# A change to a kernel

A Trainium2 kernel in raw Bass. Each change is traced through the code before it is run; then its result is given, and at the end why.

## The inputs

From the reference program:

~~~python
D_MODEL = 1024
BATCH = 1
SEQ = 512
DEPTH = 2
DEC_BATCH = 1
DEC_SEQ = 64
PAST_LEN = 128
CHUNK = 64
Q_BLOCK = 128
DSA_Q_BLOCK = 32
NORM_EPS = 1e-6
SUBLN_EPS = 1e-5
N_EVEN = (DEPTH + 1) // 2
N_ODD = DEPTH // 2
MLA_HEADS = 8
MLA_NOPE = 128
MLA_ROPE = 64
MLA_V = 128
Q_LORA = 384
KV_LORA = 256
ROPE_THETA = 10000.0
MLA_SCALE = (MLA_NOPE + MLA_ROPE) ** -0.5
DIFF_HEADS = 8
DIFF_DIM = 64
DIFF_SCALE = DIFF_DIM ** -0.5
DIFF_QK = DIFF_HEADS * 2 * DIFF_DIM
DSA_HEADS = 8
DSA_DIM = 128
DSA_W = DSA_HEADS * DSA_DIM
DSA_SCALE = DSA_DIM ** -0.5
IDX_HEADS = 8
IDX_DIM = 64
IDX_SCALE = IDX_DIM ** -0.5 * IDX_HEADS ** -0.5
DSA_TOPK = 256
NUM_BUCKETS = 32
MAX_DISTANCE = 128
REL_HEADS = 8
D_FF = -(-8 * D_MODEL // (3 * 256)) * 256
IN_EVEN = Q_LORA + KV_LORA + MLA_ROPE + 3 * DIFF_QK
SPLIT_EVEN = [Q_LORA, Q_LORA + KV_LORA, Q_LORA + KV_LORA + MLA_ROPE,
              Q_LORA + KV_LORA + MLA_ROPE + DIFF_QK, Q_LORA + KV_LORA + MLA_ROPE + 2 * DIFF_QK]
~~~

The reference program's inputs, by name, type and shape:

~~~text
x_prompt: float32 [1, 512, 1024]
x_sample: float32 [1, 64, 1024]
cache_mla_ckv: float32 [1, 1, 128, 256]
cache_mla_kpe: float32 [1, 1, 128, 64]
cache_diff_k: float32 [1, 1, 128, 8, 128]
cache_diff_v: float32 [1, 1, 128, 8, 128]
cache_dsa_k: float32 [1, 1, 128, 8, 128]
cache_dsa_v: float32 [1, 1, 128, 8, 128]
cache_dsa_kidx: float32 [1, 1, 128, 64]
g_attn_even: float32 [1, 1024]
w_in_even: float32 [1, 1024, 3776]
g_q_lora: float32 [1, 384]
w_q_up: float32 [1, 384, 1536]
g_kv_lora: float32 [1, 256]
w_kv_up: float32 [1, 256, 2048]
lambda_q1: float32 [1, 64]
lambda_k1: float32 [1, 64]
lambda_q2: float32 [1, 64]
lambda_k2: float32 [1, 64]
g_diff_subln: float32 [1, 128]
w_out_even: float32 [1, 2048, 1024]
g_attn_odd: float32 [1, 1024]
w_in_odd: float32 [1, 1024, 3656]
w_out_odd: float32 [1, 1024, 1024]
rel_bias_table: float32 [32, 8]
g_ffn: float32 [2, 1024]
w_gate: float32 [2, 1024, 2816]
w_up: float32 [2, 1024, 2816]
w_down: float32 [2, 2816, 1024]
g_final: float32 [1024]
~~~

## The kernel

This version passes the check below. Parts that the changes do not touch are left out, as marked.

~~~python
import math
from contextlib import ExitStack
import numpy as np
import concourse.bass as bass
from concourse import mybir
F32 = mybir.dt.float32
F32R = mybir.dt.float32r
BF16 = mybir.dt.bfloat16
ALU = mybir.AluOpType
ACT = mybir.ActivationFunctionType
P = 128
D = 1024
DT = D // P
SEQ, DEC, PAST = 512, 64, 128
CHUNK = 64
NT = SEQ + DEC
HALF = NT // 2
NK = NT + PAST
KHALF = NK // 2
QT = SEQ // P
TOK_TILES = QT + 1
NORM_EPS, SUBLN_EPS = 1e-6, 1e-5
HEADS = 8
# ... lines 24 to 43 left out
EVEN_LAT = Q_LORA + KV_LORA + ROPE
ODD_IDX = 3 * HEADS * HD
UNIT = 8 * P
SLOTS_SHARED, SLOTS_ALL = 3, 4
AHEAD = 2
XPARTS = 4
SQUARE, QUADRANTS = 32, P // 32
BIG = -1.0e30
TAKEN = -3.0e38
BIAS_W = SEQ + DEC + PAST
REL = SEQ + P
class Order:
    def __init__(self):
        self.names = []
        self.index = {}
    def add(self, *name):
        self.index[name] = len(self.names)
        self.names.append(name)
    def at(self, *name):
        return self.index[name]
    def made(self, *name):
        return self.index[name] + 1
# ... lines 66 to 77 left out
    first = 0 if h < 16 else 16
# ... lines 79 to 82 left out
        return [p + s - 6]
    return [h - 1] if last_of_layer(h) and kind_of(h) == "diff" and s == 7 else []
LAST_TILES = {0: 4, 2: 5, 4: 6, 5: 7}
# ... lines 86 to 91 stand in the diff
    return 2 if kind_of(g) == "mla" else 3
def k_job_slot(g):
    return 4 if kind_of(g) == "mla" else 5
# ... lines 95 to 100 left out
    first = 0 if h < 16 else 16
# ... lines 102 to 180 left out
def build(nc, a, outs, scratch):
    units, acc, tr, sc, jobs = Order(), Order(), Order(), Order(), Order()
# ... lines 183 to 227 left out
    def plan_attention(h):
# ... lines 229 to 233 left out
        for s in range(SLOTS):
            finished = []
            c = share(h, s)
# ... lines 237 to 243 stand in the diff
            if (h, s) == (17, 0):
                tr.add("p", 16, QT)
            if s == 1:
                tr.add("v", h)
                tr.add("v5", h)
                if h % 16:
                    group("pv", h - 1, use=SHORT)
# ... lines 251 to 531 left out
    for place, last_begun, used in begins:
# ... lines 533 to 537 left out
    for i, name in enumerate(units.names):
        if name[0] == "g" and name[2] == 0 or name[0] == "u" and name[2] == 0:
            assert splits[name] == [units.names[i + AHEAD]]
        if name[0] == "d":
            place = ("ahead", *name[1:]) if name[3] < AHEAD else ("d", *name[1:3], name[3] - AHEAD)
# ... lines 543 to 548 left out
    with ctx:
# ... lines 550 to 553 left out
        def size(shape, dt):
            n = int(np.prod(shape[1:])) * (2 if dt == BF16 else 4)
            return (n + 31) // 32 * 32
# ... lines 557 to 560 left out
        def overlay(start, *specs):
            out = []
            for name, shape, dt in specs:
                out.append(at(name, shape, dt, start))
                start += size(shape, dt)
            return out, start
# ... lines 567 to 574 left out
        own = nc.sbuf_usable_end // 32 * 32 - 3 * size([P, UNIT], F32)
# ... lines 576 to 580 left out
        sq_off = cursor[0]
# ... lines 582 to 595 left out
        PTh, PTl = sb("PTh", [P, QT, SEQ], F32R), sb("PTl", [P, QT, SEQ], F32R)
# ... lines 597 to 605 left out
        PR, SX = (PR0, PR1), (SX0, SX1)
# ... lines 607 to 610 left out
        YQ, YK, YV = sb("YQ", [P, NT]), sb("YK", [P, NK]), sb("YV", [P, NK])
# ... lines 612 to 617 left out
        KF, KC = sb("KF", [P, NT // SQUARE, SQUARE]), sb("KC", [P, HD])
        extras = cursor[0]
        (KPEh, KPLE), end = overlay(extras, ("KPEh", [P, NK], F32R), ("KPLE", [P, NK], F32R))
        (KPLO,), e = overlay(keys_off, ("KPLO", [P, NK], F32R))
        assert e <= cursor[0]
        KPL = (KPLE, KPLO)
        (MH0, MH1), end2 = overlay(extras, ("MH0", [P, BIAS_W], F32), ("MH1", [P, BIAS_W], F32))
        MH = (MH0, MH1)
        extras2 = max(end, end2)
        (QGh, QGl, CKh, CKl), end = overlay(
            extras2, ("QGh", [P, QLT, NT], F32R), ("QGl", [P, QLT, NT], F32R),
            ("CKh", [P, KLT, NK], F32R), ("CKl", [P, KLT, NK], F32R))
        (QPE, QPO), e = overlay(sq_off, ("QPE", [P, NT], F32R), ("QPO", [P, NT], F32R))
        QP = (QPE, QPO)
        (SEL, WIDX, TOP8, COUNT), end3 = overlay(
            extras2, ("SEL", [P, 3 * P + 2 * P + 4 * P + 192], BF16), ("WIDX", [P, TOK_TILES, HEADS], F32),
            ("TOP8", [P, 2, 8], F32), ("COUNT", [P, 4], F32))
# ... lines 635 to 640 stand in the diff
        assert e <= mix_off
        (XT,), e = overlay(arena, ("XT", [P, TOK_TILES, D], F32))
        assert e <= second
        (GR, OH, VROW, TAB), e = overlay(
            extras2, ("GR", [NG, P], F32), ("OH", [BUCKETS, REL], F32), ("VROW", [HEADS, REL], F32),
            ("TAB", [BUCKETS, HEADS], F32))
        (LV,), e = overlay(e, ("LV", [P, 4, DIFF_DIM], F32))
        (YL, SQL), e = overlay(arena, ("YL", [P, QLT + KLT, NT], F32), ("SQL", [P, QLT + KLT, NT], F32))
        assert e <= mix_off
        (CKF, CCK), end5 = overlay(mix_off, ("CKF", [P, TOK_TILES, KV_LORA + ROPE], F32), ("CCK", [P, KV_LORA + P], F32))
        assert end5 <= mix_off + 2 * size([P, 2, NT], F32)
        (KIF, KIC, KIh, KIl), e = overlay(
            arena, ("KIF", [P, TOK_TILES, IDX_DIM + HEADS], F32), ("KIC", [P, P], F32),
            ("KIh", [P, NK], F32R), ("KIl", [P, NK], F32R))
        assert e <= arena + 2 * size([P, QT, SEQ], F32)
        (G, U, TC, HX), e = overlay(
            shared, ("G", [P, 2, NT], F32), ("U", [P, 2, NT], F32), ("TC", [P, 3, HALF], F32), ("HX", [P, HALF], F32))
        (HH, T23, T4), end6 = overlay(
            e, ("HH", [P, 2 * KEPT, 2, NT], F32R), ("T23", [P, KEPT, 2, NT], F32R), ("T4", [P, KEPT, 2, HALF], F32R))
        (XD,), _ = overlay(e + 2 * size([P, 2, NT], F32), ("XD", [P, 2, 4, HALF], F32))
        (XF,), e2 = overlay(e + 4 * size([P, 2, NT], F32), ("XF", [P, DT, NT], F32))
        assert e2 <= end6
# ... lines 663 to 673 left out
        S, T = [SS[:, 0:512], SS[:, 512:1024]], [TT[:, 0:512], TT[:, 512:1024]]
        BANKS = S + T
        PAIRS = ACC + [SS, TT]
        def sem(name):
            return ctx.enter_context(nc.semaphore(name))
        raw_in = [sem(f"raw_in{i}") for i in range(SLOTS_ALL)]
        w_hi, w_lo, w_lo_pool = sem("w_hi"), sem("w_lo"), sem("w_lo_pool")
        acc_done, acc_free = sem("acc_done"), sem("acc_free")
        t_done, t_free = sem("t_done"), sem("t_free")
        s_done, s_free = sem("s_done"), sem("s_free")
        job_hi, job_lo = sem("job_hi"), sem("job_lo")
        pe_hi, pe_lo = sem("pe_hi"), sem("pe_lo")
        x_in = [sem(f"x_in{i}") for i in range(XPARTS)]
        id_in, g_in, c_in, b_in, lam_in, rope_in, cc_in = (
            sem(n) for n in ("id_in", "g_in", "c_in", "b_in", "lam_in", "rope_in", "cc_in"))
        x_turned, x_taken, kp_done, kp_taken = (sem(n) for n in ("x_turned", "x_taken", "kp_done", "kp_taken"))
        qg_hi, v_st, v_ld = sem("qg_hi"), sem("v_st"), sem("v_ld")
        corners = sem("corners")
        bias_in, kc_in, kc_pool, vc_in = [sem(f"bias_in{i}") for i in range(2)], sem("kc_in"), sem("kc_pool"), sem("vc_in")
        kf_out, vf_out, lat_out, kif_out, y_out = (sem(n) for n in ("kf_out", "vf_out", "lat_out", "kif_out", "y_out"))
        keys_made = sem("keys_made")
        chain = sem("dve_chain")
        y_made = sem("y_made")
        Y_MADE = {"q": 1, "k": 2, "v": 3}
        tail_out, tail_hi, tail_lo = sem("tail_out"), sem("tail_hi"), sem("tail_lo")
        setup_c, setup_d = sem("setup_c"), sem("setup_d")
        xg_hi, xg_lo, sq_done, sacc = sem("xg_hi"), sem("xg_lo"), sem("sq_done"), sem("sacc")
        sum_done, sum_read, inv_done, rt_done, rows_done, rstd_done = (
            sem(n) for n in ("sum_done", "sum_read", "inv_done", "rt_done", "rows_done", "rstd_done"))
# ... lines 703 to 708 stand in the diff
        prod_done, copy_done, sum_made, mix_made = (sem(n) for n in ("prod_done", "copy_done", "sum_made", "mix_made"))
        s7_hi, s7_lo, x_added, d_scaled = sem("s7_hi"), sem("s7_lo"), sem("x_added"), sem("d_scaled")
        xf_done, xd_made, tb_hi, tb_lo = (
            sem(n) for n in ("xf_done", "xd_made", "tb_hi", "tb_lo"))
        sg_done, h_out, h_hi, h_lo = (sem(n) for n in ("sg_done", "h_out", "h_hi", "h_lo"))
        h_sum, ht_hi, ht_lo, x_scaled, x_pool = (sem(n) for n in ("h_sum", "ht_hi", "ht_lo", "x_scaled", "x_pool"))
        y_done, y_root, y_rstd = sem("y_done"), sem("y_root"), sem("y_rstd")
        x_first, sq_first, sacc_first, y_first = sem("x_first"), sem("sq_first"), sem("sacc_first"), sem("y_first")
        y_taken = [sem(f"y_taken{c}") for c in range(2)]
        lam_dot, lam_exp, lat_ready, lat_inverse, lat_root, rb_recip = (
            sem(n) for n in ("lam_dot", "lam_exp", "lat_ready", "lat_inverse", "lat_root", "rb_recip"))
# ... lines 720 to 723 left out
        def stored_keys(n):
            return 16 * 2 * QUADRANTS * n
# ... lines 726 to 749 left out
        def step_of(h, t):
            return h * TOK_TILES + t
        def maps(h):
            return 2 if kind_of(h) == "diff" else 1
        def probs_made(h, t):
            n = step_of(h, t) + 1
            return (p_mixed, n - HEADS * TOK_TILES) if kind_of(h) == "diff" else (p_scaled, n)
# ... lines 757 to 780 left out
        def _(sp):
# ... lines 782 to 784 left out
            def unit_loads(name):
# ... lines 786 to 800 left out
                if w in ("q", "k", "v") and kind_of(g) != "mla":
                    src, first = (w_even, EVEN_LAT) if kind_of(g) == "diff" else (w_odd, 0)
# ... lines 803 to 807 left out
                if w == "wo":
                    src = a["w_out_even"][0] if g < 16 else a["w_out_odd"][0]
# ... lines 810 to 816 left out
            def load_unit(*name):
# ... lines 818 to 825 left out
                if name[0] == "pe":
                    wq = a["w_q_up"][0]
                    half = ROPE // 2
                    for k in range(QLT):
                        rows = wq[k * P:(k + 1) * P, :].rearrange("p (h c) -> p h c", c=HD + ROPE)
                        pe = rows[:, name[1]:name[1] + 2, HD:HD + ROPE]
                        dst = raw[:, k * P:(k + 1) * P].rearrange("p (h c) -> p h c", h=2)
                        dsw = raw[:, (QLT + k) * P:(QLT + k + 1) * P].rearrange("p (h c) -> p h c", h=2)
                        sp.dma_start(dst, pe).then_inc(loaded, 16)
# ... lines 835 to 837 left out
                for off, n, src in unit_loads(name):
                    sp.dma_start(raw_view(name, off, n), src).then_inc(loaded, 16)
# ... lines 840 to 860 left out
            sp.dma_start(scratch["bias"][:, :, 0:REL],
                         bass.AP(scratch["vrow"].tensor, 0, [[REL, HEADS], [0, P], [1, REL]])).then_inc(v_ld, 16)
# ... lines 863 to 865 left out
            def store_keys(g):
                sp.wait_ge(keys_made, g - HEADS + 1)
                dst = ("diff_k", "dsa_k")[kind_of(g) == "dsa"]
                c = slice((g % HEADS) * HD, (g % HEADS + 1) * HD)
                for name, b0, b1 in (("_prompt", 0, SEQ // SQUARE), ("_sample", SEQ // SQUARE, NT // SQUARE)):
                    tokens = outs[dst + name][:, c].rearrange("(b t) (q d) -> q t b d", t=SQUARE, d=SQUARE)
                    for q in range(QUADRANTS):
                        sp.dma_start(tokens[q], KF[q * SQUARE:(q + 1) * SQUARE, b0:b1, :]).then_inc(kf_out, 16)
                sp.wait_ge(t_free, tr.made("v5", g))
# ... lines 875 to 880 stand in the diff
                        load_unit(*name)
            def load_cached_keys(g):
                sp.wait_ge(t_done, tr.made("kc", g - 1))
                src = a["cache_diff_k"] if kind_of(g) == "diff" else a["cache_dsa_k"]
                sp.dma_start(KC[:, :], src[0, 0, :, g % HEADS, :]).then_inc(kc_in, 16)
            def attention(h):
                x = next_head(h)
                for s in range(SLOTS):
                    if s == 2 and h not in (7, 16) and x is not None and kind_of(x) != "mla":
                        load_cached_keys(x)
# ... lines 891 to 896 stand in the diff
                    sources = [tiles(w[layer], 0, DT, f * P, P) for w in (a["w_gate"], a["w_up"])]
                    n = DT
# ... lines 899 to 902 left out
                for w, src in zip("GU", sources):
# ... lines 904 to 911 left out
                    sp.dma_start(RAW[slot][:, 0:n * P].rearrange("p (k m) -> p k m", k=n), src).then_inc(raw_in[slot], 16)
# ... lines 913 to 951 left out
            for t in range(TOK_TILES):
                for taken in y_taken:
                    sp.wait_ge(taken, t + 1)
                dst = outs["y_prompt"][t * P:(t + 1) * P, :] if t < QT else outs["y_sample"]
                sp.dma_start(dst, YT[0:rows_of(t), t, :]).then_inc(y_out, 16)
# ... lines 957 to 1060 left out
        FIRST, SECOND = slice(0, HALF), slice(HALF, NT)
# ... lines 1062 to 1098 left out
        def _(pe):
# ... lines 1100 to 1257 left out
            def cached_keys_turned(g):
                out = rotate_to_tokens(("kc", g))
                pe.wait_ge(*cached_keys_in(g))
                pe.transpose(out[:, 0:P], KC[:, :], IDN[:, :]).then_inc(t_done, 1)
            def values_to_tokens(h):
# ... lines 1263 to 1269 left out
                ins.then_inc(t_done, 1)
# ... lines 1271 to 1274 left out
                ins.then_inc(t_done, 1)
            def head_scores(h, t):
# ... lines 1277 to 1295 left out
                else:
# ... lines 1297 to 1305 left out
                    if kind == "dsa" and t > 0:
                        first, n = sel_cols(t)
                        if h == 16:
                            pe.wait_ge(sel_done, IDX_TILES.index(t) + 1)
                        if t < QT:
                            masks = [(slice(0, w), IDB[:, 0:r], SEL[:, first:first + n])]
                        else:
                            if h == 16:
                                pe.wait_ge(setup_c, 9)
                            masks = [(slice(0, DEC), IDB[:, 0:r], SEL[:, first + PAST:first + n]),
                                    (slice(DEC, w), IDB[:, 0:r], SEL[:, first:first + PAST])]
                    for i, (left, right) in enumerate(products):
                        ins = pe.matmul(out[0:r, 0:w], left, right, start=(i == 0), stop=(i == len(products) - 1))
                        if i == 0:
                            for cols, mask_left, mask_right in masks:
                                pe.matmul(out[0:r, cols], mask_left, mask_right, start=False, stop=False)
                    ins.then_inc(s_done, 1)
            def turn_probs(h, t):
                out = rotate_to_tokens(("p", h, t))
                pe.wait_ge(*probs_made(h, t))
                p = PR[0][:, step_of(h, t) % 2, :]
# ... lines 1327 to 1330 left out
                    for j in range(2):
                        ins = pe.transpose(out[:, j * P:(j + 1) * P], p[:, j * DEC:j * DEC + P], IDN[:, :])
                ins.then_inc(t_done, 1)
# ... lines 1334 to 1339 stand in the diff
                        pe.matmul(out[:, j * P:SEQ], v[:, j, :], p[:, j, j * P:SEQ],
                                  start=(j == 0 and part == 0), stop=(j == QT - 1 and part == 2), skip_group_check=True)
                for j, tile in enumerate((TOK_TILES - 1, TOK_TILES)):
                    pe.matmul(out[:, SEQ:NT + DEC], Vh[:, tile, :], PS[:, j, :, :].rearrange("p a q -> p (a q)"),
                              start=(j == 0), stop=False, skip_group_check=True)
                    ins = pe.matmul(out[:, SEQ:NT], Vl[:, tile, :], PS[:, j, 0, :], start=False, stop=(j == 1),
# ... lines 1346 to 1363 left out
            def first_half(p, m, low):
                out = pair(acc.at("wo", p, m)) if low else open_pair("wo", p, m)
                wh, wl = unit_ready("wo", p, m // 4)
                cols = slice((m % 4) * P, (m % 4 + 1) * P)
# ... lines 1368 to 1375 left out
            def second_half(p, m, low, b):
                wh, wl = unit_ready("wo", p, m // 4)
                out, cols = pair(acc.at("wo", p, m)), slice(4 * P + (m % 4) * P, 4 * P + (m % 4 + 1) * P)
# ... lines 1379 to 1384 left out
                for left in (wh,) if low else (wh, wl):
                    right = (MIXl if low else MIXh)[:, 1, b * HALF:(b + 1) * HALF]
                    ins = pe.matmul(out[:, 512 * b:512 * b + HALF], left[:, cols], right, start=False, stop=low)
                if low and b:
                    ins.then_inc(acc_done, 1)
            def attention(h):
                g, x = prepared_in(h), next_head(h)
                for s in range(SLOTS):
# ... lines 1393 to 1398 left out
                        latents_to_tokens(EARLY_LATS, TOK_TILES)
                    if (h, s) == (17, 0):
# ... lines 1401 to 1407 stand in the diff
                        if h % 16:
                            weighted_values(h - 1)
# ... lines 1410 to 1442 left out
            def seven_product(what, layer, j):
# ... lines 1444 to 1463 left out
                for k in range(count):
# ... lines 1465 to 1474 left out
                    else:
                        cols = slice(right[1] * HALF, (right[1] + 1) * HALF)
# ... lines 1477 to 1755 left out
        def _(act):
# ... lines 1757 to 1777 left out
            def job(*name):
                src, hi, _ = job_of(name)
# ... lines 1780 to 1787 left out
                act.activation(hi, src, ACT.Copy).then_inc(job_hi, 1)
            def x_tile(m, norm, gcol, x_made):
                act.wait_ge(*x_made)
                if norm < 4:
                    act.activation(XGh[:, m, :], X[:, m, :], ACT.Copy, scale=GV[:, gcol + m:gcol + m + 1]).then_inc(xg_hi, 1)
# ... lines 1793 to 1822 left out
            def query_latent_hi(i):
                if i == 0:
                    act.wait_ge(v_st, 16)
                act.activation(QGh[:, i, :], YL[:, i, :], ACT.Copy, scale=GV[:, GQ + i:GQ + i + 1]).then_inc(qg_hi, 1)
# ... lines 1827 to 1844 left out
            act.wait_ge(t_done, tr.made("cc"))
            out = T[tr.at("cc") % 2]
            act.activation(CKh[:, :, NT:NK], out[:, 0:KLT * P].rearrange("p (i c) -> p i c", i=KLT), ACT.Copy)
            act.activation(KPEh[:, NT:NK], out[:, KLT * P:(KLT + 1) * P], ACT.Copy).then_inc(pt_hi, 1)
# ... lines 1849 to 1851 left out
            def cached_keys_hi(g):
                act.wait_ge(t_done, tr.made("kc", g))
                if g:
                    act.wait_ge(s_done, last_s(g - 1))
                act.activation(Kh[:, NT:NK], T[tr.at("kc", g) % 2][:, 0:P], ACT.Copy).then_inc(pt_hi, 1)
            def exponents(h, t):
# ... lines 1858 to 1864 stand in the diff
                    act.wait_ge(s_free, sc.made("s", h, t, m))
                    act.activation(PR[m][0:r, n % 2, 0:w], SX[m][0:r, 0:w], ACT.Exp, bias=STAT[0:r, n % 2, m:m + 1],
                                   scale=-1.0, accum_out=STAT[0:r, n % 2, 4 + m:5 + m]).then_inc(exp_done, 1)
            def scale_probs(h, t):
                r, w, par = rows_of(t), keys_of(t), step_of(h, t) % 2
                act.wait_ge(sum_inverse, step_of(h, t) + 1)
                p0 = PR[0][0:r, par, 0:w]
                act.activation(p0, p0, ACT.Copy, scale=STAT[0:r, par, 6:7]).then_inc(p_scaled, 1)
            def turned_hi(h, t):
                out = T[tr.at("p", h, t) % 2]
                act.wait_ge(t_done, tr.made("p", h, t))
                if h:
                    act.wait_ge(acc_done, acc.made("pv", h - 1))
                if t < QT:
                    act.activation(PTh[:, 0:t + 1, t * P:(t + 1) * P],
# ... lines 1880 to 1885 stand in the diff
                    act.wait_ge(acc_done, acc.made("bs", h - 1))
                act.activation(SQ[:, :], BO[:, h % 2, :], ACT.Square).then_inc(b_sq, 1)
            def b_root(h):
# ... lines 1889 to 1891 left out
            def attention(h):
                g, x, p = prepared_in(h), next_head(h), finished_pair(h)
                for s in range(SLOTS):
                    c = share(h, s)
                    if s == 5 and h != 15:
                        for b in rows_in(h, 6) + rows_in(h, 7):
# ... lines 1898 to 1905 stand in the diff
                        take_first_values()
                    if h == 1 and s == 4:
                        job("k", g)
# ... lines 1909 to 1948 left out
                        cached_keys_hi(x)
                    if (h, s) != (16, 2):
# ... lines 1951 to 1956 stand in the diff
                if p is not None and kind_of(p) == "diff":
                    job("o", p)
                    job("o", p + 1)
            def take_first_values():
                act.wait_ge(t_done, tr.made("v", 16))
                act.wait_ge(vf_out, 16 * 2 * 8)
                act.wait_ge(t_free, tr.made("kc", 16))
                act.activation(VF[:, 0:QT, :], T[tr.at("v", 16) % 2][:, :].rearrange("p (t d) -> p t d", t=QT),
                               ACT.Copy).then_inc(t_free, 1)
                out = T[tr.at("v5", 16) % 2]
                act.wait_ge(t_done, tr.made("v5", 16))
                act.activation(VF[0:DEC, QT, :], out[0:DEC, 0:P], ACT.Copy).then_inc(t_free, 1)
            def take_projection(what):
                before = {"q": ("v", 16), "k": ("q", 17), "v": ("k", 17)}[what]
                dst = {"q": YQ[:, :], "k": raw_keys(17)[:, 0:NT], "v": raw_values(17)[:, 0:NT]}[what]
# ... lines 1972 to 1975 left out
                act.activation(two(dst), halves(pair(acc.at(what, 17))), ACT.Copy,
                               scale=DSA_SCALE / DIFF_SCALE if what == "q" else 1.0).then_inc(acc_free, 1)
            def last_output_hi(h):
                src, hi, _ = job_of(("o", h))
                act.wait_ge(tail_out, tails(h))
                act.wait_ge(*job_room(("o", h)))
                act.activation(hi[:, 0:HALF], src[:, 0:HALF], ACT.Copy).then_inc(tail_hi, 1)
                act.wait_ge(*job_source(("o", h)))
                act.activation(hi[:, HALF:NT], src[:, HALF:NT], ACT.Copy).then_inc(job_hi, 1)
# ... lines 1985 to 1995 left out
            def seven_copy(what, layer, j):
                act.wait_ge(prod_done, prods.made({"t1": "P1", "t2": "P6", "t3": "P7", "u1": "P4"}[what], layer, j))
                if what == "u1":
                    act.wait_ge(*u_free(layer, j, False))
                    dst = U[:, j % 2, FIRST]
                else:
                    dst = TC[:, int(what[1]) - 1, :]
                    if j:
                        act.wait_ge(sum_made, sums.made({"t1": "c11", "t2": "c12", "t3": "c22"}[what], layer, j - 1))
                act.activation(dst, sum_bank(j), ACT.Copy).then_inc(copy_done, 1)
            def seven_high(what, layer, j):
                w = block_width(j)
                if what in ("WG", "A22"):
                    raw = "G" if what == "WG" else "U"
                    act.wait_ge(raw_in[slot_of[raw, layer, j]], raw_value[raw, layer, j])
                    src = raw_both(layer, j) if what == "WG" else raw_blocks(layer, j)[3]
                else:
                    act.wait_ge(mix_made, mixes.made("S2" if what == "S12" else what, layer, j))
                    src = mixed(what, w)
# ... lines 2015 to 2020 left out
                act.activation(blocks_of(layer, what, w)[0], src, ACT.Copy).then_inc(s7_hi, 1)
# ... lines 2022 to 2267 left out
        def _(dve):
# ... lines 2269 to 2400 left out
            def write_projection(g, what):
# ... lines 2402 to 2427 left out
                else:
                    dst = {"q": YQ[:, :], "k": raw_keys(g)[:, 0:NT], "v": raw_values(g)[:, 0:NT]}[what]
# ... lines 2430 to 2435 left out
            def rotated_even_lo(g):
                dve.wait_ge(pe_hi, g + 1)
                dve.tensor_tensor(QPE[ROPE:P, :], rotated(g)[0:ROPE, :], QPE[0:ROPE, :].bitcast(F32),
                                  ALU.subtract).then_inc(pe_lo, 1)
            def rotated_odd_lo(g):
                dve.wait_ge(pe_hi, g + 2)
                dve.tensor_tensor(QPO[0:ROPE, :], rotated(g)[ROPE:P, :], QPO[ROPE:P, :].bitcast(F32),
                                  ALU.subtract).then_inc(pe_lo, 1)
# ... lines 2444 to 2446 left out
            def cached_keys_lo(g):
                dve.wait_ge(pt_hi, turned.made("kc", g))
                dve.tensor_tensor(Kl[:, NT:NK], T[tr.at("kc", g) % 2][:, 0:P], Kh[:, NT:NK].bitcast(F32),
                                  ALU.subtract).then_inc(t_free, 1)
# ... lines 2451 to 2460 left out
            def take_values(h):
                dve.wait_ge(t_done, tr.made("v", h))
# ... lines 2463 to 2468 left out
                dve.wait_ge(t_done, tr.made("v5", h))
# ... lines 2470 to 2473 left out
            def row_maxima(h, t):
# ... lines 2475 to 2482 left out
                for m in range(maps(h)):
                    name = ("s", h, t, m)
                    src = S[s_bank[name]]
# ... lines 2486 to 2490 left out
                    if kind == "mla" and t == QT:
                        ins = dve.tensor_scalar(SX[m][0:r, 0:w], src[0:r, 0:w], -scale, None, ALU.mult, ALU.min, least)
                    else:
                        bias = (MASK if kind == "mla" else MH[h % 2])[0:r, SEQ - w:SEQ] if t < QT else MH[h % 2][0:r, SEQ:BIAS_W]
                        ins = dve.tensor_tensor_reduce(SX[m][0:r, 0:w], src[0:r, 0:w], bias, -scale, 3.4e38, ALU.add, ALU.min,
                                                       least)
                    ins.then_inc(s_free, 1)
            def invert_sums(h, t):
                r, par, n = rows_of(t), step_of(h, t) % 2, step_of(h, t)
# ... lines 2500 to 2504 left out
            def mix_maps(h, t):
                r, w, par = rows_of(t), keys_of(t), step_of(h, t) % 2
                dve.wait_ge(p_scaled, step_of(h, t) + 1)
# ... lines 2508 to 2513 stand in the diff
                if t < QT:
                    dve.tensor_tensor(PTl[:, 0:t + 1, t * P:(t + 1) * P], out[:, 0:(t + 1) * P].rearrange("p (j q) -> p j q", q=P),
                                      PTh[:, 0:t + 1, t * P:(t + 1) * P].bitcast(F32), ALU.subtract).then_inc(t_free, 1)
                else:
                    dve.tensor_tensor(PS[:, :, 1, :], sample_probs(out), PS[:, :, 0, :].bitcast(F32), ALU.subtract).then_inc(t_free, 1)
            def take_output(h):
                dve.wait_ge(acc_done, acc.made("pv", h))
                if h % 16 >= 2:
                    dve.wait_ge(job_lo, jobs.made("o", h - 2))
                out = pair(acc.at("pv", h))
                link(dve.tensor_copy(BO[:, h % 2, :], out[:, 0:NT]))
                dve.tensor_tensor(BO[:, h % 2, SEQ:NT], out[:, NT:NT + DEC], BO[:, h % 2, SEQ:NT], ALU.add).then_inc(acc_free, 1)
# ... lines 2526 to 2563 left out
            def attention(h):
                g, x, p = prepared_in(h), next_head(h), finished_pair(h)
                for s in range(SLOTS):
                    c = share(h, s)
                    if kind_of(h) == "diff" and 1 <= s < 1 + TOK_TILES:
# ... lines 2569 to 2574 stand in the diff
                            write_selection(LATE_TILES)
                            take_keys(h)
                    if (h, s) == (17, 1):
                        take_keys(h)
                    if s == 1 and h != 16:
                        take_values(h)
                    if keys_early(h, s):
# ... lines 2582 to 2588 stand in the diff
                    if (h, s) == (15, 3):
                        evacuate(("wo", *out_tile(h, s)), add_to_x(out_tile(h, s)[1]))
                    if h == 16 and s == 4:
# ... lines 2592 to 2634 left out
            def last_output(h):
                out = pair(acc.at("pv", h))
                dve.wait_ge(acc_done, acc.made("pv", h))
# ... lines 2638 to 2640 left out
                dve.tensor_tensor(BO[:, h % 2, SEQ:NT], out[:, NT:NT + DEC], BO[:, h % 2, SEQ:NT], ALU.add).then_inc(acc_free, 1)
# ... lines 2642 to 2690 left out
            def seven_low(what, layer, j):
# ... lines 2692 to 2694 left out
                if what == "WG":
                    src = raw_both(layer, j)
                elif what == "A22":
                    src = raw_blocks(layer, j)[3]
                else:
                    src = mixed(what, w)
# ... lines 2701 to 2969 left out
            def take_result(t):
                r = rows_of(t)
                dve.wait_ge(t_done, tr.made("y", t, 0))
# ... lines 2973 to 2994 left out
        def _(pool):
            def begin(*place):
                for name in splits[place]:
                    if by_pool(name):
                        slot, n = slot_of[name], unit_cols[name]
                        pool.wait_ge(w_hi, units.made(*name))
                        pool.tensor_tensor(WL[slot][:, 0:n], RAW[slot][:, 0:n], WH[slot][:, 0:n].bitcast(F32),
                                           ALU.subtract).then_inc(w_lo_pool, 1)
            def job(*name):
# ... lines 3004 to 3009 stand in the diff
                    if norm in (2, 4) and m + AHEAD < DT - AHEAD:
                        begin("d", norm // 2 - 1, LAST_PART, m + AHEAD)
# ... lines 3012 to 3031 left out
            pool.memset(MASK[0:CHUNK, SEQ - CHUNK:SEQ], BIG).then_inc(setup_c, 1)
# ... lines 3033 to 3038 left out
            for i, lam in enumerate(("lambda_q1", "lambda_k1", "lambda_q2", "lambda_k2")):
                pool.dma_start(LV[:, i, :], bass.AP(a[lam].tensor, 0, [[0, P], [1, DIFF_DIM]])).then_inc(lam_in, 16)
# ... lines 3041 to 3051 left out
            def load_bias(h):
# ... lines 3053 to 3057 left out
                for row, rows, c0, n, at_0 in ((0, P, 0, SEQ - CHUNK, P - 1), (CHUNK, CHUNK, SEQ - CHUNK, CHUNK, SEQ - 1 + CHUNK),
                                               (0, DEC, SEQ, DEC, SEQ - 1), (0, DEC, SEQ + DEC, PAST, 3 * P - 1)):
                    src = bass.AP(scratch["bias"].tensor, (h % HEADS) * P * BIAS_W + row * (BIAS_W - 1) + at_0,
                                  [[BIAS_W - 1, rows], [1, n]])
                    pool.dma_start(MH[h % 2][row:row + rows, c0:c0 + n], src).then_inc(bias_in[h % 2], 16)
            def mask_corners():
                for tile in MH:
                    pool.memset(tile[0:CHUNK, SEQ - CHUNK:SEQ], BIG).then_inc(corners, 1)
            def load_cached_keys(g):
                if g > 8:
                    pool.wait_ge(t_done, tr.made("kc", g - 1))
                else:
                    pool.wait_ge(s_done, last_s(g - 1))
                src = a["cache_diff_k"] if kind_of(g) == "diff" else a["cache_dsa_k"]
                pool.dma_start(KC[:, :], src[0, 0, :, g % HEADS, :]).then_inc(kc_pool, 16)
            def load_cached_values(g):
                pool.wait_ge(job_lo, jobs.made("v", g - 1))
                src = a["cache_diff_v"] if kind_of(g) == "diff" else a["cache_dsa_v"]
                pool.dma_start(VF[:, TOK_TILES, :], src[0, 0, :, g % HEADS, :]).then_inc(vc_in, 16)
            def store_latents():
                pool.wait_ge(t_free, tr.made("lat", QT))
                for name, c0, c1 in (("mla_ckv", 0, KV_LORA), ("mla_kpe", KV_LORA, KV_LORA + ROPE)):
                    pool.dma_start(outs[name + "_prompt"].rearrange("(t p) d -> p t d", p=P), CKF[:, 0:QT, c0:c1]).then_inc(lat_out, 16)
                    pool.dma_start(outs[name + "_sample"], CKF[0:DEC, QT, c0:c1]).then_inc(lat_out, 16)
            def attention(h):
                g, x, p = prepared_in(h), next_head(h), finished_pair(h)
                for s in range(SLOTS):
# ... lines 3085 to 3106 left out
                    if s == 6:
# ... lines 3108 to 3113 left out
                        if kind_of(h) != "mla" and h not in (14, 15) and h + 2 < len(ALL_HEADS):
                            load_bias(h + 2)
                        if h >= 16 and g is not None:
# ... lines 3117 to 3123 stand in the diff
            def tail(h, norm):
                if kind_of(h) == "diff":
                    job("o", h - 1)
                src, hi, lo = job_of(("o", h))
                for b, (made, value, signal) in enumerate(((tail_hi, tails(h), tail_lo), (job_hi, jobs.made("o", h), job_lo))):
                    c = slice(b * HALF, (b + 1) * HALF)
                    pool.wait_ge(made, value)
                    pool.tensor_tensor(lo[:, c], src[:, c], hi[:, c].bitcast(F32), ALU.subtract).then_inc(signal, 1)
                begin("wo", h - 1, 0)
                begin("wo", h - 1, 1)
            def hidden_product(layer, f):
# ... lines 3135 to 3160 left out
                if kind == "first":
                    pool.tensor_tensor(kept_t1(pos), kept_b12(pos), first, ALU.subtract).then_inc(h_sum, 1)
                else:
                    i = pos - half_of(p)
                    pool.wait_ge(h_sum, hsums.made("T1", layer, p, i))
                    pool.tensor_tensor(kept_t1(i), u[:, SECOND], kept_t1(i), ALU.subtract).then_inc(h_sum, 1)
                    pool.tensor_tensor(kept_b12(i), u[:, SECOND], kept_b12(i), ALU.subtract).then_inc(h_sum, 1)
            def hidden_lo(layer, f):
# ... lines 3169 to 3172 left out
                if kind != "first" and not deferred(f):
                    pool.tensor_tensor(lo, u, hi.bitcast(F32), ALU.subtract).then_inc(h_lo, 1)
                else:
                    second = kept_t1(pos) if kind == "first" else kept_b12(pos)
                    pool.tensor_tensor(lo[:, FIRST], HX[:, :] if deferred(f) else u[:, FIRST], hi[:, FIRST].bitcast(F32), ALU.subtract)
                    pool.tensor_tensor(lo[:, SECOND], second, hi[:, SECOND].bitcast(F32), ALU.subtract).then_inc(h_lo, 1)
            def sums_lo(layer, f):
# ... lines 3180 to 3188 left out
                pool.tensor_tensor(u, u, kept_t1(i), ALU.subtract).then_inc(h_sum, 1)
                pool.wait_ge(ht_hi, hsplits.made("T4", layer, p, i))
                pool.tensor_tensor(T4[:, i, 1, :], U[:, buffer_of(f), FIRST], T4[:, i, 0, :].bitcast(F32),
                                   ALU.subtract).then_inc(ht_lo, 1)
# ... lines 3193 to 3313 left out
def kernel(**inputs):
# ... lines 3315 to 3317 left out
    arrays, args, outs = {}, {}, {}
    given = {name: np.ascontiguousarray(inputs[name]) for name in _INS} | _constants()
    for name, v in given.items():
        arrays[f"in_{name}_dram"] = v
        args[name] = nc.dram_tensor(f"in_{name}_dram", v.shape, mybir.dt.from_np(v.dtype), kind="ExternalInput").ap()
    rows = {"prompt": SEQ, "sample": DEC}
    for group, n in rows.items():
        for name, cols, _ in [("y", D, None)] + _TOKEN_OUTS:
            key = f"{name}_{group}"
            outs[key] = nc.dram_tensor(f"out_{key}_dram", (n, cols), F32, kind="ExternalOutput").ap()
    scratch = {"vrow": nc.dram_tensor("bias_row", (HEADS, REL), F32, kind="Internal").ap(),
               "bias": nc.dram_tensor("bias_tiles", (HEADS, P, BIAS_W), F32, kind="Internal").ap()}
# ... lines 3330 to 3336 left out
~~~

## The check

Each version is built for the chip and then run in the instruction-level simulator with its race detector on. The run must end, and the outputs must be finite and agree with the reference within bounds. A version can fail by a data race, a semaphore race, a deadlock, NaN or inf, wrong values, a read of memory that it has not written, or a refusal by the build. The simulator fills memory that was never written with NaN and refuses most reads of bytes that still belong to an earlier tile. The race detector takes semaphore waits and drains, with what follows from them, as order. Queue order serves between TensorE's matmuls and transposes, except in the row-tile case below; on another engine it does not order a compute instruction's write after an earlier compute instruction's read, whatever the distance. It also counts as data races, when nothing orders them, two engines on one PSUM bank and 32-partition quadrant, reads included; two matmuls from different row tiles of one tiling mode into one bank and quadrant; and two Pool instructions in which different Q7 cores both read or both write the same 16 partitions, the cores being counted from each operand's start partition. A wait on an engine's compute instruction covers its earlier compute instructions. Most reads of SBUF or PSUM bytes last written under another tensor's name are refused, padding included.

## Change 1, to the kernel above

~~~diff
--- before.py
+++ after.py
@@ -86,6 +86,12 @@
 LATENT_TILES = {2: 4, 5: 5, 6: 6, 7: 7}
 def early_output(h):
     return h - 1 if h % 2 and kind_of(h) == "dsa" else None
+BLOCK_TILES = (2, 3)
+BLOCK_HEADS = (8, 9, 10, 11, 12, 13, 14, 17, 18, 19, 20, 21, 22)
+def in_blocks(h, t):
+    return h in BLOCK_HEADS and t in BLOCK_TILES
+def block_number(h, t):
+    return BLOCK_HEADS.index(h) * len(BLOCK_TILES) + BLOCK_TILES.index(t)
 def q_job_slot(g):
     if g in (1, 2):
         return 1
@@ -237,7 +243,7 @@
             if s < TOK_TILES:
                 for m in range(2 if k == "diff" else 1):
                     scores(("s", h, s, m), m if k == "diff" else s % 2)
-            if 2 <= s < 2 + TOK_TILES and (h, s) != (16, 6):
+            if 2 <= s < 2 + TOK_TILES and (h, s) != (16, 6) and not in_blocks(h, s - 2):
                 tr.add("p", h, s - 2)
             if (h, s) == (16, 4):
                 tr.add("kc", x)
@@ -635,6 +641,10 @@
         assert end3 <= own
         (YK1, YV1), e = overlay(end3, ("YK1", [P, NT], F32), ("YV1", [P, NT], F32))
         assert e <= own
+        (PB2, PF2, PF3), e = overlay(e, ("PB2", [P, 3 * P], F32), ("PF2", [P, 3, P], F32), ("PF3", [P, 4, P], F32))
+        assert e <= own
+        (PB3,), e = overlay(sq_off + size([P, NT], F32), ("PB3", [P, SEQ], F32))
+        PB, PF = {2: PB2, 3: PB3}, {2: PF2, 3: PF3}
         (QIh, QIl), end3 = overlay(end3, ("QIh", [P, 4, NT], F32R), ("QIl", [P, 4, NT], F32R))
         (SCO,), e = overlay(mix_off, ("SCO", [P, 2 * P + 3 * P + 4 * P + DEC + PAST], F32))
         (SQB,), e = overlay(arena, ("SQB", [P, DT, NT], F32))
@@ -703,6 +713,8 @@
         lat_sq, sq_added, qg_lo = sem("lat_sq"), sem("sq_added"), sem("qg_lo")
         exp_done, sum_inverse, p_scaled, p_mixed = sem("exp_done"), sem("sum_inverse"), sem("p_scaled"), sem("p_mixed")
         pt_hi = sem("pt_hi")
+        pb_made, pf_hi, pf_lo = (sem(n) for n in ("pb_made", "pf_hi", "pf_lo"))
+        pb_out, pf_in = ({t: sem(f"{n}{t}") for t in BLOCK_TILES} for n in ("pb_out", "pf_in"))
         b_sq, rb_sqrt = sem("b_sq"), sem("rb_sqrt")
         sco_done, late_weighed, late_sco, sel_done = (sem(n) for n in ("sco_done", "late_weighed", "late_sco", "sel_done"))
         kidx_hi, kidx_lo = sem("kidx_hi"), sem("kidx_lo")
@@ -875,6 +887,32 @@
                 dst = ("diff_v", "dsa_v")[kind_of(g) == "dsa"]
                 sp.dma_start(outs[dst + "_prompt"][:, c].rearrange("(t p) d -> p t d", p=P), VF[:, 0:QT, :]).then_inc(vf_out, 16)
                 sp.dma_start(outs[dst + "_sample"][:, c], VF[0:DEC, QT, :]).then_inc(vf_out, 16)
+            def turned_place(t):
+                return outs["y_prompt"].tensor, BLOCK_TILES.index(t) * P * SEQ
+            def store_blocks(h, t):
+                b = BLOCK_HEADS.index(h)
+                sp.wait_ge(pb_made, block_number(h, t) + 1)
+                if b:
+                    sp.wait_ge(pf_in[t], 16 * b)
+                place, first = turned_place(t)
+                for q in range(QUADRANTS):
+                    dst = bass.AP(place, first + q * SQUARE, [[P, SQUARE], [P * SQUARE, QUADRANTS * (t + 1)], [1, SQUARE]])
+                    sp.dma_start(dst, PB[t][q * SQUARE:(q + 1) * SQUARE, 0:(t + 1) * P].rearrange(
+                        "p (b q) -> p b q", q=SQUARE)).then_inc(pb_out[t], 16)
+            def load_turned(h, t):
+                b = BLOCK_HEADS.index(h)
+                sp.wait_ge(pb_out[t], 16 * QUADRANTS * (b + 1))
+                if b:
+                    sp.wait_ge(pf_lo, block_number(BLOCK_HEADS[b - 1], t) + 1)
+                place, first = turned_place(t)
+                src = bass.AP(place, first, [[P, P], [P * P, t + 1], [1, P]])
+                sp.dma_start(PF[t][:, :, :], src).then_inc(pf_in[t], 16)
+            def turn_through_memory(h):
+                for t in BLOCK_TILES:
+                    store_blocks(h, t)
+                    if t > BLOCK_TILES[0]:
+                        load_turned(h, t - 1)
+                load_turned(h, BLOCK_TILES[-1])
             def load_next(*place):
                 for name in splits[place]:
                     if name[0] not in ("g", "u", "d"):
@@ -891,6 +929,8 @@
                     if s == 4 and kind_of(h) != "mla":
                         store_keys(h)
                     load_next("slot", h, s)
+                if h in BLOCK_HEADS:
+                    turn_through_memory(h)
             def load_pair(layer, j):
                 if is_gate(j):
                     f = FFN_PAIRS[j][1]
@@ -1334,6 +1374,8 @@
             def weighted_values(h):
                 out = open_pair("pv", h)
                 pe.wait_ge(t_free, tr.made("p", h, QT))
+                if h in BLOCK_HEADS:
+                    pe.wait_ge(pf_lo, block_number(h, BLOCK_TILES[-1]) + 1)
                 pe.wait_ge(job_lo, jobs.made("v", h))
                 for j in range(QT):
                     for part, (v, p) in enumerate(((Vh, PTh), (Vh, PTl), (Vl, PTh))):
@@ -1401,7 +1443,7 @@
                         turn_probs(16, QT)
                     if h == 22 and s in (4, 5):
                         output_tile(*out_tile(h, s))
-                    if 2 <= s < 2 + TOK_TILES and (h, s) != (16, 6):
+                    if 2 <= s < 2 + TOK_TILES and (h, s) != (16, 6) and not in_blocks(h, s - 2):
                         turn_probs(h, s - 2)
                     if s == 1:
                         values_to_tokens(h)
@@ -1858,7 +1900,11 @@
                 kind, r, w = kind_of(h), rows_of(t), keys_of(t)
                 n = step_of(h, t)
                 if n >= 2:
-                    act.wait_ge(t_done, tr.made("p", *divmod(n - 2, TOK_TILES)))
+                    before = divmod(n - 2, TOK_TILES)
+                    if in_blocks(*before):
+                        act.wait_ge(pb_made, block_number(*before) + 1)
+                    else:
+                        act.wait_ge(t_done, tr.made("p", *before))
                 if h == 16 and t == 0:
                     act.wait_ge(kif_out, 16 * 2)
                 for m in range(maps(h)):
@@ -1880,6 +1926,11 @@
                                    out[:, 0:(t + 1) * P].rearrange("p (j q) -> p j q", q=P), ACT.Copy).then_inc(pt_hi, 1)
                 else:
                     act.activation(PS[:, :, 0, :], sample_probs(out), ACT.Copy).then_inc(pt_hi, 1)
+            def loaded_hi(h, t):
+                act.wait_ge(pf_in[t], 16 * (BLOCK_HEADS.index(h) + 1))
+                act.wait_ge(acc_done, acc.made("pv", h - 1))
+                act.activation(PTh[:, 0:t + 1, t * P:(t + 1) * P], PF[t][:, :, :],
+                               ACT.Copy).then_inc(pf_hi, 1)
             def b_square(h):
                 act.wait_ge(acc_free, acc.made("pv", h))
                 if h > 8:
@@ -1898,8 +1949,10 @@
                             b_root(b)
                     if h == 0 and s == 4:
                         job("k", g)
-                    if 2 <= s < 2 + TOK_TILES and (h, s) not in ((15, 5), (16, 4)):
+                    if 2 <= s < 2 + TOK_TILES and (h, s) not in ((15, 5), (16, 4)) and not in_blocks(h, s - 2):
                         turned_hi(h, s - 2)
+                    if s == 7 and h in BLOCK_HEADS:
+                        loaded_hi(h, 3)
                     if h in OUTPUT_FIRST and s == 2:
                         job("o", p + 1)
                     if h == 16 and s == 1:
@@ -1951,6 +2004,8 @@
                         begin("slot", h, s)
                     if h < 16 and g is not None and s == k_job_slot(g) == 5:
                         job("k", g)
+                    if s == 5 and h in BLOCK_HEADS:
+                        loaded_hi(h, 2)
                     if s == 5 and h < 7 and h % 2 and h > 1:
                         rotated_even_hi(g)
                         rotated_odd_hi(g)
@@ -2508,6 +2563,13 @@
                 p0 = PR[0][0:r, par, 0:w]
                 dve.scalar_tensor_tensor(out=p0, in0=PR[1][0:r, par, 0:w], scalar=STAT[0:r, par, 7:8], in1=p0,
                                          op0=ALU.mult, op1=ALU.add).then_inc(p_mixed, 1)
+            def probs_to_blocks(h, t):
+                b, n = BLOCK_HEADS.index(h), step_of(h, t)
+                dve.wait_ge(*probs_made(h, t))
+                if b:
+                    dve.wait_ge(pb_out[t], 16 * QUADRANTS * b)
+                w = (t + 1) * P
+                dve.transpose(PB[t][:, 0:w], PR[0][:, n % 2, 0:w]).then_inc(pb_made, 1)
             def turned_lo(h, t):
                 out = T[tr.at("p", h, t) % 2]
                 dve.wait_ge(pt_hi, turned.made("p", h, t))
@@ -2569,6 +2631,8 @@
                         mix_maps(h, s - 1)
                     if s < TOK_TILES:
                         row_maxima(h, s)
+                    if s and in_blocks(h, s - 1):
+                        probs_to_blocks(h, s - 1)
                     if h == 16 and s < 3:
                         select_rounds(LATE_TILES, *LATE_ROUNDS[s:s + 2])
                         if s == 2:
@@ -2582,7 +2646,7 @@
                         write_projection(c[0], "k")
                     if out_early(h, s):
                         evacuate(("wo", *out_tile(h, s)), add_to_x(out_tile(h, s)[1]))
-                    if 2 <= s < 2 + TOK_TILES:
+                    if 2 <= s < 2 + TOK_TILES and not in_blocks(h, s - 2):
                         turned_lo(h, s - 2)
                     if s == 4 and h in (10, 12, 14, 15):
                         b_mean(h - 1)
@@ -3004,6 +3068,11 @@
                 src, hi, lo = job_of(name)
                 pool.wait_ge(job_hi, jobs.made(*name))
                 pool.tensor_tensor(lo, src, hi.bitcast(F32), ALU.subtract).then_inc(job_lo, 1)
+            def loaded_lo(h, t):
+                cols = slice(t * P, (t + 1) * P)
+                pool.wait_ge(pf_hi, block_number(h, t) + 1)
+                pool.tensor_tensor(PTl[:, 0:t + 1, cols], PF[t][:, :, :],
+                                   PTh[:, 0:t + 1, cols].bitcast(F32), ALU.subtract).then_inc(pf_lo, 1)
             def add_squares(norm):
                 for m in range(DT if norm < 4 else DT - 1):
                     n = XFIN * norm + m
@@ -3117,7 +3186,11 @@
                             job("q", g)
                     if h < 16 and g is not None and s == k_job_slot(g) == 5:
                         job("k", g)
+                    if s == 7 and h in BLOCK_HEADS:
+                        loaded_lo(h, 3)
                     begin("slot", h, s)
+                    if s == 5 and h in BLOCK_HEADS:
+                        loaded_lo(h, 2)
                 if p is not None and kind_of(p) == "diff":
                     job("o", p)
                     job("o", p + 1)
~~~

### Trace

1. The hunks, in order.
- Constants: `BLOCK_TILES` = (2, 3), 13 `BLOCK_HEADS`; `block_number` runs 0 to 25.
- Planner: `tr` loses ("p", h, 2) and ("p", h, 3) for those heads, so later indices shift.
- Space: PB2, PF2, PF3 follow YV1; PB3 lies at `sq_off + size([P, NT], F32)`.
- Semaphores: pb_made, pf_hi, pf_lo; pb_out and pf_in per tile.
- SP: stores PB to `y_prompt` DRAM, loads PF back, after the eight slots.
- PE: pv waits pf_lo and skips two turns.
- ACT: exponents' wait is changed; `loaded_hi` at s=5 and s=7.
- DVE: `probs_to_blocks`; turned_lo is skipped.
- Pool: `loaded_lo` at s=5 and s=7.

2. Does the index arithmetic give a full transpose? VectorE transposes 32×32 blocks only, by the Trainium skill's VectorE page. PB[32q+i, 32b+j] therefore holds prob[query 32q+j, key 32b+i]. The store address is `first + q*SQUARE` + i·128 + b·4096 + j = first + key·128 + query. For t=2 there are 12 blocks, 384 keys, 49152 elements. For t=3 there are 16 blocks, 65536 elements starting at 65536. Both fit in y_prompt's 524288. The load `[[P, P], [P * P, t + 1], [1, P]]` gives PF[key, j, query], the layout of PTh[:, 0:t+1, t*P:...]. PF2 is [P,3,P] and PF3 [P,4,P], so the shapes agree. The values come out right.

3. Operand legality. The transpose is SBUF to SBUF, 128 partitions by 384 or 512, both multiples of 32. PB and PF are F32. PR's declaration is left out, but `pe.transpose` takes it with IDN, as it takes F32 KC. The SBUF side of each DMA takes its partitions from dim 0: 32 for the stores, 128 for the load. Neither casts, so SP may issue them. Legal as far as printed.

4. PB's lifetime. DVE waits `*probs_made(h, t)`: p_mixed from itself for diff, p_scaled from ACT for dsa. At b=0 no earlier store exists. At b=1 it waits pb_out[t] ≥ 64, which is four full DMAs of 16. At b=12 it waits 768, all twelve earlier heads. SP's next four stores wait for pb_made of the new block, which itself follows that wait, so increments of two heads cannot mix. Each pb_out wait asks for the full total, as the DMA page demands.

5. DRAM ordering. Is the second head's store ordered after the first head's load? `sp.wait_ge(pf_in[t], 16 * b)` closes the write after read. The load waits `pb_out[t]` ≥ 64(b+1), closing the read after write. The four stores touch disjoint query columns. The final y stores wait y_taken, which descends from pv 22, hence from pf_lo and both final loads.

6. PF and PTh/PTl. load_turned at b>0 waits pf_lo of the preceding block head and the same tile; for h=17 that is head 14, blocks 12 and 13, values 13 and 14. Pool issues 2 at s=5 and 3 at s=7, so the counter order matches block_number. ACT issues pf_hi in the same order. loaded_hi waits acc_done for pv h-1; heads 7 (for 8) and 16 (for 17) exist, since the planner adds "pv" for h % 16 nonzero. Pool writes PTl after pf_hi and so inherits that wait. PE waits pf_lo for t=3, which covers Pool's earlier t=2 work and ACT's copies behind it. Every written column is covered.

7. PR reuse. exponents step (h,4) has n-2 = (h,2) and waits pb_made, issued by DVE at s=3. Step (h+1,0) looks at (h,3), issued at s=4. No remaining printed wait names a removed ("p", h, 2 or 3): weighted_values uses QT, which stays. The order `turned` is built in lines left out, and whether it follows tr cannot be read.

8. Deadlock: SP places the turn after slot 7, yet ACT blocks at s=5 on pf_in[2]. Does an SP load in slots 6 or 7 need something ACT does after that point? load_next loads the names in splits[place], and RAW has at least three slots, so a load should wait on a unit three earlier. Three projection units plus about one wo unit fall in a head's eight slots. A cycle would need four or more of them in slots 6 and 7. ACT's begin at s=5 precedes loaded_hi, and Pool's begin at s=5 precedes loaded_lo. load_unit's exact waits are left out, but this count leaves room.
SP's other waits are kc of head h, keys_made, and v5 at DVE s=1, none later than s=5. DVE and PE in slots 5 to 7 have no wait of their own on pf_in, pf_hi or pf_lo. PE's new wait is at s=1 of h+1.

9. Could DVE at s=t+1 block ACT's scale_probs for dsa? p_scaled needs sum_inverse. For diff, mix_maps stands first in the same slot and already needs that tile's p_scaled, so invert_sums there lies in slot t. The dsa call site is left out. probs_to_blocks comes after row_maxima(h, s), so ACT's next exponents are not starved whichever way ACT orders them. No cycle is visible.

10. Extras space. From extras2: SEL 2688, WIDX 160, TOP8 64, COUNT 32 give end3 = +2944. YK1 and YV1 reach +7552, PB2 +9088, PF2 +10624, PF3 +12672. QGl covers +6912 to +13824 and is mla query latent, last used preparing head 7, before head 8. QIh (9216 bytes from +2944) and QIl overlap too; they serve the index scores, and the late selection ends in head 16 by s=2. DVE's select_rounds precede its head 17 write of PB2, and SP's load follows pb_made. Heads 15 and 16, with the layer change between them, use no block buffer. LV ends at +6688, clear of PB2.

11. PB3 occupies 2048 bytes from sq_off+2304, inside QPO's 2304. QPO is last read by mla scores, and DVE at head 8 has waited on later s_done. b_square writes `SQ[:, :]`, the shape of one NT row, 2304 bytes; if SQ is first at sq_off, PB3 begins just past it. Which tensor is allocated next is in lines 582-595, left out. It must be idle in heads 0 to 7, since QPO overlays it, which rules out BO. A diff-only helper there, such as a subln row, would collide with b_root; a second norm square buffer would be idle in heads 8 to 14 and 17 to 22. The printed lines do not settle it.

12. Weighing. The address algebra, both DMA handshakes and the three compute counters close. The riskiest new access is PB3 over the bytes after SQ, for which no printed line names the owner; next is SP's late turn against ACT's s=5 wait, with a small unit count in its favour. For DRAM reuse the closing line is `sp.wait_ge(pf_in[t], 16 * b)`. The forecast is a pass, with a data race at PB3 as the likeliest alternative.

Verdict before the run: it passes the check (chance of passing: 75 in 100).

### Result

The version passed the check. It also gave the right result on a Trainium2 chip.

## Why change 1 passed

A near version failed with a semaphore race:

~~~text
SemaphoreRace: SP (I-317) waits for semaphore $173 pb_out >= 64, which can be met by SP (I-307) (incremented it to 16), SP (I-308) (incremented it to 32), SP (I-309) (incremented it to 48), SP (I-310) (incremented it to 64) and also by SP (I-312) (incremented it to 80), SP (I-313) (incremented it to 96), SP (I-314) (incremented it to 112), SP (I-315) (incremented it to 128): on hardware the wait may pass after either.
~~~

From that version to this one:

~~~diff
--- before.py
+++ after.py
@@ -714,5 +714,6 @@
         exp_done, sum_inverse, p_scaled, p_mixed = sem("exp_done"), sem("sum_inverse"), sem("p_scaled"), sem("p_mixed")
         pt_hi = sem("pt_hi")
-        pb_made, pb_out, pf_in, pf_hi, pf_lo = (sem(n) for n in ("pb_made", "pb_out", "pf_in", "pf_hi", "pf_lo"))
+        pb_made, pf_hi, pf_lo = (sem(n) for n in ("pb_made", "pf_hi", "pf_lo"))
+        pb_out, pf_in = ({t: sem(f"{n}{t}") for t in BLOCK_TILES} for n in ("pb_out", "pf_in"))
         b_sq, rb_sqrt = sem("b_sq"), sem("rb_sqrt")
         sco_done, late_weighed, late_sco, sel_done = (sem(n) for n in ("sco_done", "late_weighed", "late_sco", "sel_done"))
@@ -887,24 +888,24 @@
                 sp.dma_start(outs[dst + "_prompt"][:, c].rearrange("(t p) d -> p t d", p=P), VF[:, 0:QT, :]).then_inc(vf_out, 16)
                 sp.dma_start(outs[dst + "_sample"][:, c], VF[0:DEC, QT, :]).then_inc(vf_out, 16)
-            def turned_place(i):
-                return outs["y_prompt"].tensor, i * P * SEQ
+            def turned_place(t):
+                return outs["y_prompt"].tensor, BLOCK_TILES.index(t) * P * SEQ
             def store_blocks(h, t):
-                k, i = block_number(h, t), BLOCK_TILES.index(t)
-                sp.wait_ge(pb_made, k + 1)
-                if k >= len(BLOCK_TILES):
-                    sp.wait_ge(pf_in, 16 * (k - len(BLOCK_TILES) + 1))
-                place, first = turned_place(i)
+                b = BLOCK_HEADS.index(h)
+                sp.wait_ge(pb_made, block_number(h, t) + 1)
+                if b:
+                    sp.wait_ge(pf_in[t], 16 * b)
+                place, first = turned_place(t)
                 for q in range(QUADRANTS):
                     dst = bass.AP(place, first + q * SQUARE, [[P, SQUARE], [P * SQUARE, QUADRANTS * (t + 1)], [1, SQUARE]])
                     sp.dma_start(dst, PB[t][q * SQUARE:(q + 1) * SQUARE, 0:(t + 1) * P].rearrange(
-                        "p (b q) -> p b q", q=SQUARE)).then_inc(pb_out, 16)
+                        "p (b q) -> p b q", q=SQUARE)).then_inc(pb_out[t], 16)
             def load_turned(h, t):
-                k, i = block_number(h, t), BLOCK_TILES.index(t)
-                sp.wait_ge(pb_out, 16 * QUADRANTS * (k + 1))
-                if k >= len(BLOCK_TILES):
-                    sp.wait_ge(pf_lo, k - len(BLOCK_TILES) + 1)
-                place, first = turned_place(i)
+                b = BLOCK_HEADS.index(h)
+                sp.wait_ge(pb_out[t], 16 * QUADRANTS * (b + 1))
+                if b:
+                    sp.wait_ge(pf_lo, block_number(BLOCK_HEADS[b - 1], t) + 1)
+                place, first = turned_place(t)
                 src = bass.AP(place, first, [[P, P], [P * P, t + 1], [1, P]])
-                sp.dma_start(PF[t][:, :, :], src).then_inc(pf_in, 16)
+                sp.dma_start(PF[t][:, :, :], src).then_inc(pf_in[t], 16)
             def turn_through_memory(h):
                 for t in BLOCK_TILES:
@@ -1927,5 +1928,5 @@
                     act.activation(PS[:, :, 0, :], sample_probs(out), ACT.Copy).then_inc(pt_hi, 1)
             def loaded_hi(h, t):
-                act.wait_ge(pf_in, 16 * (block_number(h, t) + 1))
+                act.wait_ge(pf_in[t], 16 * (BLOCK_HEADS.index(h) + 1))
                 act.wait_ge(acc_done, acc.made("pv", h - 1))
                 act.activation(PTh[:, 0:t + 1, t * P:(t + 1) * P], PF[t][:, :, :],
@@ -2564,8 +2565,8 @@
                                          op0=ALU.mult, op1=ALU.add).then_inc(p_mixed, 1)
             def probs_to_blocks(h, t):
-                k, n = block_number(h, t), step_of(h, t)
+                b, n = BLOCK_HEADS.index(h), step_of(h, t)
                 dve.wait_ge(*probs_made(h, t))
-                if k >= len(BLOCK_TILES):
-                    dve.wait_ge(pb_out, 16 * QUADRANTS * (k - len(BLOCK_TILES) + 1))
+                if b:
+                    dve.wait_ge(pb_out[t], 16 * QUADRANTS * b)
                 w = (t + 1) * P
                 dve.transpose(PB[t][:, 0:w], PR[0][:, n % 2, 0:w]).then_inc(pb_made, 1)
~~~

The weakest place is `turn_through_memory`. SP issues the four stores of tile 2, then the four of tile 3, and only then waits to load tile 2 back. Eight DMAs can be in flight at that wait.

What keeps it right is the pair of per-tile dictionaries, `pb_out, pf_in = ({t: sem(f"{n}{t}") for t in BLOCK_TILES} ...)`. In head 8 `sp.wait_ge(pb_out[2], 64)` can be met only by tile 2's four stores. The next head's stores to the same semaphore follow `pb_made`, which DVE raises only after waiting for the earlier full total.

The near version had one `pb_out`. Its wait `16 * QUADRANTS * (k + 1)` is 64 for k = 0. The message lists I-307 to I-310 (up to 64) and I-312 to I-315 (up to 128), likely tile 2's and tile 3's stores, and I-317 likely `load_turned(8, 2)`. The single `pf_in` had the same form: both loads can be in flight when ACT waits for 16. No message shows that one.

The rule is in the message, and the Trainium skill's DMA page gives the hardware reason: SDMA engines finish independently, so another DMA's increments can fill a shared count before the first has landed. The near version on a chip: not run.

The trace in hindsight. The forecast was right. Step 4 decided it: it counts 64 and 768 on `pb_out[t]` and shows that two heads' increments cannot mix. Mixing between tiles 2 and 3 within one head, the near version's fault, was never posed as a question. It is closed only through step 1's "pb_out and pf_in per tile".



Step 8 rested on an estimated unit count, "about one wo unit", and on `load_unit` waits left out. Steps 9 and 11 rested on left-out lines (the dsa call site, the tensor after SQ), and so did step 7 on `turned`. The pass settles in the checker that SP's late turn does not deadlock and that PB3 meets no race. The right result on a chip agrees.

To carry over. When DMAs for two buffers are issued before a wait for the first alone, check that each buffer has its own completion semaphore, and that the next DMA on that semaphore is ordered after the wait for the earlier total or after the increments that make up that total.
